# A change to a kernel

A Trainium2 kernel in Tile. Each change is traced through the code before it is run; then its result is given, and at the end why.

## The inputs

From the reference program:

~~~python
D_MODEL = 1024
BATCH = 1
SEQ = 512
DEPTH = 1
CHUNK = 64
EPS = 1e-6
D_MIX = D_MODEL
D_A = D_MIX // 2
A_HEADS = 4
A_HEAD_DIM = D_A // A_HEADS
GMLP_BLOCK = 128
D_B = D_MIX - D_A
B_HEADS = 4
B_KEY_DIM = D_B // B_HEADS
B_VAL_DIM = D_B // B_HEADS
D_BK = B_HEADS * B_KEY_DIM
D_BV = B_HEADS * B_VAL_DIM
D_IN = 2 * D_A + 2 * D_BK + 2 * D_BV
N_GROUPS = 4
EXPERTS_PER_GROUP = 8
N_EXPERTS = N_GROUPS * EXPERTS_PER_GROUP
TOP_K_IN_GROUP = 2
D_EXPERT = D_MODEL // 2
MOE_BLOCK = 256
DEPTH_2 = 2
N_MIXERS = 4
CONV_WIDTH = 3
CONV_DIM = D_MODEL
DIL_WINDOWS = (128, 512, 2048)
DIL_RATES = (1, 4, 16)
DIL_HEADS = 8
DIL_HEAD_DIM = D_MODEL // DIL_HEADS
DIL_DIM = DIL_HEADS * DIL_HEAD_DIM
SWA_HALF = 128
SWA_Q_HEADS = 16
SWA_KV_HEADS = 4
SWA_HEAD_DIM = 64
SWA_DIM = SWA_Q_HEADS * SWA_HEAD_DIM
DIFF_HEADS = 8
DIFF_HEAD_DIM = D_MODEL // (2 * DIFF_HEADS)
DIFF_DIM = DIFF_HEADS * 2 * DIFF_HEAD_DIM
Q_BLOCK = 128
ROPE_THETA = 10000.0
NORM_EPS = 1e-6
SUBLN_EPS = 1e-5
def setup_inputs(seed=0):
    out = dict(first_inputs(seed))
    for name, value in second_inputs(seed + 1).items():
        if name != "x":
            out[name + "_2"] = value
    return out
def setup_inputs(seed=0):
    import zlib
    import numpy as np
    out = dict(_drawn_inputs(seed))
    spreads = {}
    factors = {'gmlp_v_gain': 2.936,
     'hgrn_lower_bounds': 4.022,
     'b_group_router': 6.424,
     'b_expert_router': 3.454,
     'norm_g_2': 5.666,
     'final_g_2': 2.822}
    for name, (base, spread) in spreads.items():
        noise = np.random.default_rng([zlib.crc32(name.encode()), seed]).standard_normal(out[name].shape)
        drawn = base * np.exp(spread * noise) if base else spread * noise
        out[name] = __import__('jax').numpy.asarray(drawn.astype(out[name].dtype))
    for name, factor in factors.items():
        out[name] = (out[name] * factor).astype(out[name].dtype)
    return out
~~~

## The kernel

This version passes the check below. Parts that the changes do not touch are left out, as marked.

~~~python
from collections import deque
from functools import partial
from contextlib import ExitStack
import concourse.bass as bass
import concourse.tile as tile
from concourse import mybir
from concourse._compat import with_exitstack
F32 = mybir.dt.float32
F32R = mybir.dt.float32r
BF = mybir.dt.bfloat16
I32 = mybir.dt.int32
AF = mybir.ActivationFunctionType
OP = mybir.AluOpType
AX = mybir.AxisListType
PSUM = bass.MemoryType.PSUM
S, D = 512, 1024
KT = D // 128
NT = S // 128
NE, NG, EPG = 32, 4, 8
CAP = 64
NEXTRA = 8
NPAIR = NE // 2
HEADS = 8
EPS = 1e-6
BIG = 1.0e6
NEG = -1.0e30
SLOTS = 21
@with_exitstack
def kernel_body(
# ... lines 30 to 32 left out
    w_out, norm2_gain, w_group_router, b_group_router, w_expert_router, b_expert_router,
    w_gate, w_up, w_down, final_gain, c_2, norm_g_2, w_mod_2, b_mod_2, conv_w_in_2, conv_k_2,
    conv_w_out_2, dil_w_in_2, dil_w_out_2, final_g_2, rope_cos, rope_sin, out,
    dbg=None,
):
    nc = tc.nc
    V, A, P, T = nc.vector, nc.scalar, nc.gpsimd, nc.tensor
    dbg = dbg or {}
    cp = ctx.enter_context(tc.tile_pool(name="const", bufs=1))
    wp = ctx.enter_context(tc.tile_pool(name="big", bufs=SLOTS))
    sp = ctx.enter_context(tc.tile_pool(name="small", bufs=2))
    pp = ctx.enter_context(tc.tile_pool(name="psum", bufs=8, space=PSUM))
    ctx.enter_context(tc.manual_schedule())
    live = [0]
    def W(shape, dt=F32, name="w"):
        live[0] += 1
        return wp.tile(shape, dt, tag="w", name=name)
    def free(*ts):
        live[0] -= len(ts)
    def bank(shape=(128, 512), name="ps"):
        return pp.tile(list(shape), F32, tag="b", name=name)
    def mm(o, l, r, start, stop):
        T.matmul(o, l, r, start=start, stop=stop)
    specs = []
    loaded, parts, wlive = {}, {}, [0]
    at = {"load": 0, "split": 0, "taken": 0, "reserve": 2, "ahead": 2, "depth": 2, "most": SLOTS}
    def want(src, shape, cut=True):
        specs.append((src, shape, cut))
        return len(specs) - 1
    def emit_load():
        j = at["load"]
        src, shape, _ = specs[j]
        loaded[j] = W(shape, name="ld")
        wlive[0] += 0 if specs[j][2] else 1
        nc.sync.dma_start(loaded[j], src)
        at["load"] = j + 1
    def emit_split(cuts=1):
        j = at["split"]
        while at["load"] <= j:
            emit_load()
        _, shape, cut = specs[j]
        at["split"] = j + 1
        if cut:
            raw = loaded.pop(j)
            hi = W(shape, F32R, name="hi")
            lo = W(shape, F32R, name="lo")
            parts[j] = (hi, lo)
            n = shape[1] // cuts
            for a in range(cuts):
                r = slice(a * n, (a + 1) * n)
                A.activation(hi[:, r], raw[:, r], AF.Copy)
                V.tensor_tensor(lo[:, r], raw[:, r], hi[:, r].bitcast(F32), op=OP.subtract)
                if a == cuts - 1:
                    free(raw)
                yield
    def pump():
        while (at["load"] < len(specs) and at["load"] - at["split"] < at["depth"]
               and live[0] < SLOTS - at["reserve"] and wlive[0] < at["most"]):
            emit_load()
    def presplit():
        j = at["split"]
        if j < at["load"] and j < at["taken"] + at["ahead"] and live[0] < SLOTS - 1 and specs[j][2]:
            for _ in emit_split():
                pass
    def get(j):
        while at["split"] <= j:
            for _ in emit_split():
                pass
        at["taken"] = j + 1
        return parts.pop(j) if specs[j][2] else loaded.pop(j)
    side, back = deque(), deque()
    def step(queue):
        while queue:
            try:
                next(queue[0])
                return
            except StopIteration:
                queue.popleft()
    def drain(queue=side):
        while queue:
            step(queue)
    def feat_spec(src, c0):
        return want(src[:, c0:c0 + 256].rearrange("(k p) f -> p k f", p=128), [128, 8, 256])
    def tok_spec(src, c0, order=(0, 1)):
        return [want(src[a * 512:(a + 1) * 512, c0:c0 + 512].rearrange("(k p) f -> p k f", p=128),
                     [128, 4, 512]) for a in order]
    xr = x[0].rearrange("(t p) d -> p t d", p=128)
    h = cp.tile([128, NT, D], F32, name="h")
# ... lines 121 to 129 left out
    for t in range(NT):
        nc.sync.dma_start(h[:, t, :], xr[:, t, :])
        if t == 0:
            nc.sync.dma_start(g1[:, 0, :], norm1_gain[0:1, :].to_broadcast([128, D]))
            emit_load()
    ident = cp.tile([128, 128], F32, name="ident")
    ones = cp.tile([128, 128], F32, name="ones")
    jp = cp.tile([128, 128], F32, name="jp")
    P.iota(jp, pattern=[[1, 128]], base=0, channel_multiplier=-1, allow_small_or_imprecise_dtypes=True)
    V.tensor_scalar(ident, jp, 0.0, None, op0=OP.is_equal)
    mhalf = cp.tile([128, 8], F32, name="mhalf")
    V.memset(mhalf, -0.5)
    def rstd(out, ss, n, eps, w):
        P.tensor_scalar(out, ss, 1.0 / n, eps, op0=OP.mult, op1=OP.add)
        P.tensor_tensor(out, out, mhalf[:, :w], op=OP.pow)
    class Split:
        def __init__(self):
            self.t = {}
        def quad(self, a):
            if a not in self.t:
                self.t[a] = [W([128, 4, 512], F32R, name=n) for n in ("ah", "al")]
            return self.t[a]
        def __getitem__(self, k):
            hi, lo = self.quad(k // 4)
            return hi[:, k % 4, :], lo[:, k % 4, :]
        def free(self):
            for t in self.t.values():
                free(*t)
    def sumsq(t, src, out, junk):
        if t % 4 == 2:
            V.scalar_tensor_tensor(junk[:, 1, :], src, 1.0, src, op0=OP.mult, op1=OP.mult, accum_out=out)
        else:
            A.activation(junk[:, 0, :], src, AF.Square, accum_out=out)
    def turn_split(dst, half, t, src):
        pt = bank()
        c = slice(t * 128, (t + 1) * 128)
        for k in range(4):
            T.transpose(pt[:, k * 128:(k + 1) * 128], src[:, k * 128:(k + 1) * 128], ident)
        p3 = pt.rearrange("p (k s) -> p k s", k=4)
        hi, lo = dst.quad(half)
        A.activation(hi[:, :, c], p3, AF.Copy)
        V.tensor_tensor(lo[:, :, c], p3, hi[:, :, c].bitcast(F32), op=OP.subtract)
    LB, NB2, BS, NGC, BM, CK, CC = 0, 8, 16, 20, 36, 84, 108
    NROW = 116
    rows = cp.tile([NROW, 128], F32, name="rows")
    cols = cp.tile([128, NROW], F32, name="cols")
    ph = ExitStack()
    hp_ = ph.enter_context(tc.tile_pool(name="phase1", bufs=1))
    smask = hp_.tile([128, 512], F32, name="smask")
    cm_f = hp_.tile([128, 128], F32, name="cm_f")
    cmask = hp_.tile([128, 128], I32, name="cmask")
    sv = hp_.tile([128, 4, 2, 4], F32, name="sv")
    so = hp_.tile([128, 4, 4, 2], F32, name="so")
    dec = hp_.tile([128, 4, 8], F32, name="dec")
    lbt = hp_.tile([128, 6, 4], F32, name="lbt")
    lb, oml = lbt[:, 0, :], lbt[:, 1, :]
    RUN = 6
    def run_group(ps, terms, first=True, last=True):
        terms = list(terms)
        for n, (l, r) in enumerate(terms):
            mm(ps, l, r, first and n == 0, last and n == len(terms) - 1)
            if n % RUN == RUN - 1:
                yield
    def passes(pairs):
        for lh, ll, rh, rl in pairs:
            yield lh, rh
            yield lh, rl
            yield ll, rh
    def feat_job(j, act, evac, m0):
        hi, lo = get(j)
        for m in range(2):
            ps = bank()
            c = slice(m * 128, (m + 1) * 128)
            yield from run_group(ps, passes(
                (hi[:, k, c], lo[:, k, c], *act[k]) for k in range(KT)))
            evac(m0 + m, ps)
        free(hi, lo)
    def half_pass(ps, w, act, t, a, first, last):
        c = slice(t * 128, (t + 1) * 128)
        return run_group(ps, passes(
            (act[4 * a + k][0][:, c], act[4 * a + k][1][:, c], w[0][:, k, :], w[1][:, k, :])
            for k in range(4)), first, last)
    def tok_job(js, act, evac, order=(0, 1)):
        ps = {}
        for n, a in enumerate(order):
            w = get(js[n])
            for t in range(NT):
                if n == 0:
                    ps[t] = bank()
                yield from half_pass(ps[t], w, act, t, a, n == 0, n == 1)
                if n == 1:
                    evac(t, ps[t])
            free(*w)
    def tile_job(js, act, evac, order=(0, 1)):
        wts = [get(j) for j in js]
        for t in range(NT):
            ps = bank()
            for n, a in enumerate(order):
                yield from half_pass(ps, wts[n], act, t, a, n == 0, n == 1)
            evac(t, ps)
        free(*[b for w in wts for b in w])
    def drive(gen, every=2, back_every=2):
        n = 0
        for _ in gen:
            n += 1
            pump()
            presplit()
            if n % every == 0:
                step(side)
            if n % back_every == 0:
                step(back)
    mods = {}
    def mod_task(l, eng):
        acc = W([128, 2, D], name="acc")
        m = cp.tile([128, 24], F32, name=f"mod{l}")
        wms = deque()
        todo = [(part, n) for part in range(3) for n in range(4)]
        def load(part, n):
            wm = W([128, 2, D], name="wm")
            eng.dma_start(wm, w_mod_2[l, n * 256:(n + 1) * 256, part * D:(part + 1) * D]
                          .rearrange("(k p) f -> p k f", p=128))
            wms.append(wm)
        load(*todo[0])
        for i, (part, n) in enumerate(todo):
            if i + 1 < len(todo):
                load(*todo[i + 1])
            yield
            wm = wms.popleft()
            dst = acc[:, part % 2, :]
            for k in range(2):
                s = cs[:, 2 * n + k:2 * n + k + 1]
                if n + k == 0:
                    V.tensor_scalar(dst, wm[:, k, :], s, None, op0=OP.mult)
                else:
                    V.scalar_tensor_tensor(dst, wm[:, k, :], s, dst, op0=OP.mult, op1=OP.add)
                yield
            free(wm)
            if n == 3:
                for _ in range(3):
                    yield
                pc = bank()
                for j in range(8):
                    mm(pc[:, j:j + 1], dst[:, j * 128:(j + 1) * 128], ones[:, 0:1], True, True)
                b = BM + 24 * l + 8 * part
                V.tensor_tensor(m[:, 8 * part:8 * part + 8], pc[:, :8], cols[:, b:b + 8], op=OP.add)
                yield
        V.scalar_tensor_tensor(m[:, 8:16], m[:, 8:16], 1.0, cols[:, NGC + 8 * l:NGC + 8 * l + 8],
                               op0=OP.add, op1=OP.mult)
        mods[l] = (m[:, 0:8], m[:, 8:16], m[:, 16:24])
        free(acc)
        yield
    def gate_rows(l, gb):
        for a in range(2):
            pt = bank()
            for k in range(4):
                T.transpose(pt[:, k * 128:(k + 1) * 128], mods[l][2][:, 4 * a + k:4 * a + k + 1].to_broadcast([128, 128]), ident)
            A.activation(gb[:, a * 512:(a + 1) * 512], pt, AF.Copy)
    cs = cp.tile([128, 8], F32, name="cs")
    xs = [W([128, 2, D], name="xs") for _ in range(2)]
    junk = W([128, 2, D], name="junk")
    ss1 = cp.tile([128, 8], F32, name="ss1")
    nT = Split()
    def norm1(t):
        x_t = xs[t // 2][:, t % 2, :]
        sumsq(t, h[:, t, :], ss1[:, t:t + 1], junk)
        rstd(ss1[:, 4 + t:5 + t], ss1[:, t:t + 1], D, EPS, 1)
        V.scalar_tensor_tensor(x_t, h[:, t, :], ss1[:, 4 + t:5 + t], g1[:, 0, :], op0=OP.mult, op1=OP.mult)
    def turn1(t):
        for half in range(2):
            turn_split(nT, half, t, xs[t // 2][:, t % 2, half * 512:(half + 1) * 512])
    for pos, n, ap in (
            [(LB, 8, hgrn_lower_bounds.rearrange("l (r c) -> (l r) c", c=128)),
# ... lines 302 to 305 left out
            + [(CK, 24, conv_k_2[0].rearrange("j (r c) -> (j r) c", c=128)),
               (CC, 8, c_2[0].rearrange("(r c) -> r c", c=128))]):
        nc.sync.dma_start(rows[pos:pos + n, :], ap)
    rowg = W([128, 4, 512], name="rowg")
    ws = rowg[:, 2, :].rearrange("p (g j) -> p g j", g=4)
    wsT = rowg[:, 3, :].rearrange("p (g j) -> p g j", g=4)
    nc.sync.dma_start(rowg[:, 0, :], gmlp_v_gain[0:1, :].to_broadcast([128, 512]))
    nc.sync.dma_start(rowg[:, 1, :], hgrn_out_gain[0:1, :].to_broadcast([128, 512]))
    nc.sync.dma_start(ws, gmlp_w_s[0].rearrange("g i j -> i g j"))
    pump()
    norm1(0)
    turn1(0)
    norm1(1)
    for _ in emit_split(2):
        pass
    turn1(1)
    at["ahead"] = 0
    def start():
        for t in range(2, NT):
# ... lines 325 to 337 left out
        V.tensor_scalar(cm_f, jp, 0.0, None, op0=OP.is_ge)
# ... lines 339 to 358 left out
    IV = W([128, 4, 512], name="iv")
    def ev_i(t, ps):
        A.activation(IV[:, t, :], ps, AF.Copy)
    drive(tok_job(j_i, nT, ev_i), every=1)
    drain()
    free(*xs, junk, g1)
    HA, HB = {}, {}
    HO = W([128, 4, 512], name="ho")
    def ev_f(m, ps):
        F, K = HA[m // 2][:, m % 2, :], HA[m // 2][:, 2 + m % 2, :]
        A.activation(F, ps, AF.Sigmoid)
        V.tensor_scalar(F, F, oml[:, m:m + 1], lb[:, m:m + 1], op0=OP.mult, op1=OP.add)
        V.tensor_scalar(K, F, -1.0, 1.0, op0=OP.mult, op1=OP.add)
    def ev_q(m, ps):
        Q = HB[m // 2][:, m % 2, :]
        A.activation(Q, ps, AF.Sigmoid)
        V.tensor_tensor(Q, ps, Q, op=OP.mult)
    def ch(ap):
        return ap.rearrange("p (c s) -> p c s", s=64)
    hgrn_done = []
    def hgrn(a):
# ... lines 380 to 401 left out
        for _ in range(8):
# ... lines 403 to 405 left out
        SC, KDT = ([hd[:, i + l, :] for l in range(2)] for i in (0, 2))
        ST = W([128, 2, 8, 128], name="st")
# ... lines 408 to 439 left out
        for l in range(2):
# ... lines 441 to 455 left out
            sq = sp.tile([128, 512], F32, name="sq", tag="sq")
# ... lines 457 to 469 left out
    GV = W([128, 4, 512], name="gv")
    def ev_v(t, ps):
        gv = GV[:, t, :]
        A.activation(gv, ps, AF.Gelu)
        sq = sp.tile([128, 512], F32, name="sq", tag="sq")
        A.activation(sq, gv, AF.Square)
        V.tensor_reduce(sv[:, t, 0, :], sq.rearrange("p (g e) -> p g e", e=128), axis=AX.X, op=OP.add)
        rstd(sv[:, t, 1, :], sv[:, t, 0, :], 128, EPS, 4)
        g3 = gv.rearrange("p (g e) -> p g e", e=128)
        V.tensor_tensor(g3, g3, sv[:, t, 1, :, None].to_broadcast([128, 4, 128]), op=OP.mult)
        V.tensor_tensor(gv, gv, rowg[:, 0, :], op=OP.mult)
    drive(tok_job(j_v, nT, ev_v), every=1)
    MX = W([128, 4, 512], name="mx")
    def gmlp_mix():
        for n in range(4):
            pm = bank()
            for g in range(4):
                c = slice(g * 128, (g + 1) * 128)
                mm(pm[:, c], wsT[:, g, :], GV[:, n, c], True, True)
            V.tensor_tensor(MX[:, n, :].rearrange("p (g e) -> p g e", e=128),
                            pm.rearrange("p (g e) -> p g e", e=128),
                            cols[:, BS:BS + 4, None].to_broadcast([128, 4, 128]), op=OP.add)
            yield
        free(GV)
    side.append(gmlp_mix())
    cT = Split()
    def ev_g(t, ps):
        while len(hgrn_done) < 2:
            step(side)
        sg = sp.tile([128, 512], F32, name="sg", tag="sg")
        A.activation(sg, ps, AF.Sigmoid)
        V.tensor_tensor(sg, sg, ps, op=OP.mult)
        V.tensor_tensor(sg, sg, rowg[:, 1, :], op=OP.mult)
        V.tensor_tensor(HO[:, t, :], HO[:, t, :], sg, op=OP.mult)
    drive(tok_job(j_g, nT, ev_g))
    free(IV)
    def cat_b():
        yield
        yield
        for t in range(NT):
            turn_split(cT, 1, t, HO[:, t, :])
            yield
        free(HO)
    side.append(cat_b())
    def cat_a(t):
        yield
        turn_split(cT, 0, t, MX[:, t, :])
        yield
    def ev_u(t, ps):
        gu = sp.tile([128, 512], F32, name="gu", tag="sg")
        A.activation(gu, ps, AF.Gelu)
        V.tensor_tensor(MX[:, t, :], MX[:, t, :], gu, op=OP.mult)
        side.append(cat_a(t))
    drive(tok_job(j_u, nT, ev_u), every=1)
# ... lines 524 to 536 left out
    def moe_get(j):
        at["split"] = at["taken"] = j + 1
        while at["load"] <= j:
            emit_load()
        return loaded.pop(j)
    ph.close()
    ph = ExitStack()
    rp = ph.enter_context(tc.tile_pool(name="phase2", bufs=1))
    def small(shape, name, dt=F32):
        return rp.tile(shape, dt, name=name)
# ... lines 547 to 549 left out
    P.iota(io32, pattern=[[0, NT], [1, NE]], base=0, channel_multiplier=0, allow_small_or_imprecise_dtypes=True)
# ... lines 551 to 553 left out
    P.iota(io256, pattern=[[1, 256]], base=0, channel_multiplier=0, allow_small_or_imprecise_dtypes=True)
    pcol = small([128, NPAIR + NEXTRA], "pcol", F32)
    P.iota(pcol, pattern=[[128, NPAIR + NEXTRA]], base=0, channel_multiplier=1, allow_small_or_imprecise_dtypes=True)
# ... lines 557 to 559 left out
    V.tensor_scalar(tri_b, jp, 0.0, None, op0=OP.is_gt)
# ... lines 561 to 566 left out
    hH = [W([128, 2, D], F32R, name="hH") for _ in range(2)]
    hL = [W([128, 2, D], F32R, name="hL") for _ in range(2)]
    ss2 = small([128, 3, NT], "ss2")
    lg = small([128, NT, NG + NE], "lg")
    def route_half(t, a):
        c = slice(a * 512, (a + 1) * 512)
        sq = sp.tile([128, 512], F32, name="sq", tag="sq")
        A.activation(sq, h[:, t, c], AF.Square, accum_out=ss2[:, a, t:t + 1])
        pt = bank()
        for k in range(4):
            T.transpose(pt[:, k * 128:(k + 1) * 128], h[:, t, (4 * a + k) * 128:(4 * a + k + 1) * 128], ident)
        nr = sp.tile([128, 4, 128], F32, name="nr", tag="sg")
# ... lines 579 to 594 left out
    def split_in(t):
        r = ss2[:, 2, t:t + 1]
        H = hH[t // 2][:, t % 2, :]
        A.activation(H, h[:, t, :], AF.Copy, scale=r)
        V.scalar_tensor_tensor(hL[t // 2][:, t % 2, :], h[:, t, :], r, H.bitcast(F32), op0=OP.mult, op1=OP.subtract)
    def ev_o(a):
        def ev(t, ps):
            c = slice(a * 512, (a + 1) * 512)
            V.tensor_tensor(h[:, t, c], h[:, t, c], ps, op=OP.add)
            side.append(route_half(t, a))
        return ev
    at["depth"], at["reserve"], at["most"] = 30, 4, 8
    drive(tok_job(j_o[0], cT, ev_o(0), (1, 0)), every=1)
# ... lines 608 to 610 left out
    drive(tile_job(j_o[1], cT, ev_o(1), (1, 0)), every=1)
# ... lines 612 to 616 left out
    drain()
    def bc(ap, shape):
        return ap.to_broadcast(shape)
    gl = lg[:, :, 0:NG]
# ... lines 621 to 624 left out
    ga, gb = small([128, NT, NG], "ga"), small([128, NT, NG], "gb")
    ea, eb = small([128, NT, NE], "ea"), small([128, NT, NE], "eb")
    on1 = [small([128, NT, NE], f"on{c}") for c in range(2)]
    mb = small([128, NT, NE], "mb", BF)
    def first_max(src, n, io, m, idx, oh, tmp):
        V.tensor_reduce(m, src, axis=AX.X, op=OP.max)
        V.tensor_tensor(tmp, src, bc(m[:, :, None], [128, NT, n]), op=OP.is_equal)
        V.scalar_tensor_tensor(tmp, tmp, -100.0, io, op0=OP.mult, op1=OP.add)
        V.tensor_reduce(idx, tmp, axis=AX.X, op=OP.min)
        V.tensor_tensor(oh, io100, bc(idx[:, :, None], [128, NT, n]), op=OP.is_equal) if n == NE else \
            V.tensor_tensor(oh, io100[:, :, :NG], bc(idx[:, :, None], [128, NT, n]), op=OP.is_equal)
# ... lines 636 to 646 left out
    V.tensor_tensor(mb, on1[0], on1[1], op=OP.add)
# ... lines 648 to 663 left out
    V.tensor_tensor(sl, sl, rk, op=OP.add)
    V.tensor_scalar(ov, rk, float(CAP), BIG, op0=OP.is_ge, op1=OP.mult)
    V.tensor_tensor(sl, sl, ov, op=OP.add)
    V.tensor_reduce(gs, gb, axis=AX.X, op=OP.add)
    V.tensor_tensor(tq, mx[:, 1, :], mx[:, 0, :], op=OP.subtract)
    A.activation(w2, tq, AF.Exp)
    V.tensor_scalar(w1, w2, 1.0, None, op0=OP.add)
    V.tensor_tensor(w1, w1, gs, op=OP.mult)
    V.reciprocal(w1, w1)
    V.tensor_tensor(w2, w2, w1, op=OP.mult)
    RW = W([128, 4, 512], name="RW")
    def rows_of(n, src):
        pt = bank()
        for t in range(NT):
            T.transpose(pt[:, t * 128:(t + 1) * 128], bc(src[:, t:t + 1], [128, 128]), ident)
        if n % 2:
            A.activation(RW[:, n, :], pt, AF.Copy)
        else:
            V.tensor_copy(RW[:, n, :], pt)
    for n, src in enumerate((sl[:, 0, :], sl[:, 1, :], w1, w2)):
        rows_of(n, src)
    at["reserve"], at["most"] = 0, 12
    pump()
    XT, OT, OHT = {}, {}, {}
    wsl = small([128, 2, NPAIR + NEXTRA], "wsl")
    s256 = small([128, 2, NT], "s256")
    def gather(q, codes=None):
        V.tensor_scalar(s256, sl if codes is None else codes, -256.0 * q, None, op0=OP.add)
        og = W([128, 2, NT, 256], F32R, name="og")
        ohr = og[:, 0]
        for t in range(NT):
            V.tensor_scalar(og[:, 1, t, :], io256, s256[:, 0, t:t + 1], None, op0=OP.is_equal)
            V.scalar_tensor_tensor(ohr[:, t, :], io256, s256[:, 1, t:t + 1], og[:, 1, t, :].bitcast(F32),
                                   op0=OP.is_equal, op1=OP.add)
        XT[q] = W([128, KT, 256], name="XT")
        for k in range(KT):
            px = bank()
            n = 0
            for t in range(NT):
                for src in (hH, hL):
                    mm(px[:, :256], src[t // 2][:, t % 2, k * 128:(k + 1) * 128], ohr[:, t, :], n == 0, n == 7)
                    n += 1
            A.activation(XT[q][:, k, :], px[:, :256], AF.Copy, scale=n2c[:, k:k + 1])
        free(og)
    def two_half(ps, lhs, ws, n):
        for k in range(n):
            for e in range(2):
                mm(ps[64 * e:64 * e + 64], lhs(e, k), ws[e, k // 4][:, k % 4, :], k == 0, k == n - 1)
    def pair(p, fetch, between, last=False, drop=False):
        X = XT[p // 2]
        off = (p % 2) * 128
        ms = W([128, 4, 512], name="ms")
        sil, ht = ms[:, 0, :], ms[:, 1, :]
        tmp = sp.tile([128, 512], F32, name="tmp", tag="sq")
        oht = sp.tile([128, 512], F32R, name="oht", tag="sg")
        pc = pcol[:, p:p + 1]
        V.tensor_scalar(tmp, RW[:, 0, :], pc, None, op0=OP.is_equal)
        V.scalar_tensor_tensor(oht, RW[:, 1, :], pc, tmp, op0=OP.is_equal, op1=OP.add)
        for c in range(2):
            V.scalar_tensor_tensor(tmp, RW[:, c, :], pc, RW[:, 2 + c, :], op0=OP.is_equal, op1=OP.mult,
                                   accum_out=wsl[:, c, p:p + 1])
        V.tensor_tensor(wsl[:, 0, p:p + 1], wsl[:, 0, p:p + 1], wsl[:, 1, p:p + 1], op=OP.add)
        def wfree(ws):
            wlive[0] -= len(ws)
            free(*ws.values())
            ws.clear()
            pump()
        pg, pu = bank(), bank()
        for n, ps in enumerate((pg, pu)):
            for a in range(2):
                ws = {(e, 0): fetch(n, e, a) for e in range(2)}
                for k in range(4):
                    for e in range(2):
                        mm(ps[64 * e:64 * e + 64], X[:, 4 * a + k, off + 64 * e:off + 64 * e + 64],
                           ws[e, 0][:, k, :], a + k == 0, 4 * a + k == 7)
                wfree(ws)
        if drop:
            free(X)
        A.activation(sil, pg, AF.Silu)
        V.tensor_tensor(sil, sil, pu, op=OP.mult)
        between()
        pt = bank()
        for k in range(4):
            T.transpose(pt[:, k * 128:(k + 1) * 128], sil[:, k * 128:(k + 1) * 128], ident)
        A.activation(ht, pt, AF.Copy)
        free(ms)
        O = W([128, 2, D], F32R, name="O")
        OT[p] = (O[:, 0, :], O[:, 1, :], O)
        OHT[p] = oht
        for a in range(2):
            po = bank()
            c = slice(a * 512, (a + 1) * 512)
            ws = {(e, 0): fetch(2, e, a) for e in range(2)}
            two_half(po, lambda e, k: ht[:, k * 128 + 64 * e:k * 128 + 64 * e + 64], ws, 4)
            wfree(ws)
            A.activation(OT[p][0][:, c], po, AF.Copy, scale=wsl[:, 0, p:p + 1])
            V.scalar_tensor_tensor(OT[p][1][:, c], po, wsl[:, 0, p:p + 1], O[:, 0, c].bitcast(F32),
                                   op0=OP.mult, op1=OP.subtract)
            if last:
                combine(p, (a,))
    def combine(p, halves=(0, 1)):
        for t in range(NT):
            for a in halves:
                c = slice(a * 512, (a + 1) * 512)
                pb = bank()
                for n in range(2):
                    mm(pb, OHT[p][:, t * 128:(t + 1) * 128], OT[p][n][:, c], n == 0, n == 1)
                V.tensor_tensor(h[:, t, c], h[:, t, c], pb, op=OP.add)
        if halves[-1] == 1:
            free(OT[p][2])
    def static(p):
        return lambda n, e, a: moe_get(jd[2 * p + e, a] if n == 2 else (jg, ju)[n][2 * p + e, a])
    xb, xe = small([128, 4, NE], "xb"), small([1, 16, NE], "xe")
    xi, xj = small([1, 17], "xi", I32), small([1, 16], "xj")
    xbas = small([128, 2, NT], "xbas")
    def count_more():
        V.tensor_scalar(xb[:, 0, :], cnt, float(CAP), None, op0=OP.is_gt)
        for n in range(2, S // CAP):
            V.scalar_tensor_tensor(xb[:, 0, :], cnt, float(CAP * n), xb[:, 0, :], op0=OP.is_gt, op1=OP.add)
        V.tensor_tensor_scan(xb[:, 1, :], ones[:, :NE], xb[:, 0, :], 0.0, op0=OP.mult, op1=OP.add)
        V.tensor_tensor(xb[:, 2, :], xb[:, 1, :], xb[:, 0, :], op=OP.subtract)
        V.tensor_tensor(xe, xb[0:1, 1:2, :].to_broadcast([1, 16, NE]), io256[0:1, 0:16, None].to_broadcast([1, 16, NE]),
                        op=OP.is_le)
        V.tensor_reduce(xj, xe, axis=AX.X, op=OP.add)
        V.tensor_scalar(xi[:, 0:16], xj, float(NE - 1), None, op0=OP.min)
        V.tensor_copy(xi[:, 16:17], xb[0:1, 1, NE - 1:NE])
        return nc.values_load(xi[0:1, 16:17], min_val=0, max_val=16)
    def dynamic(j):
        ex = [nc.sync.value_load(xi[0:1, 2 * j + e:2 * j + e + 1], min_val=0, max_val=NE - 1) for e in range(2)]
        def fetch(n, e, a):
            t = W([128, 4, 512], name="wx")
            wlive[0] += 1
            src = (w_gate, w_up, w_down)[n][0, bass.ds(ex[e], 1)]
            src = src[:, :, a * 512:(a + 1) * 512] if n == 2 else src[:, a * 512:(a + 1) * 512, :]
            nc.sync.dma_start(t, src.rearrange("o (k q) f -> q (o k) f", q=128))
            return t
        return fetch
    def more_codes():
        for c in range(2):
            V.tensor_tensor(eb, on1[c], xb[:, 2:3, :].to_broadcast([128, NT, NE]), op=OP.mult)
            V.tensor_reduce(xbas[:, c, :], eb, axis=AX.X, op=OP.add)
        V.tensor_scalar(xbas, xbas, float(CAP), CAP * (NE - 1.0), op0=OP.mult, op1=OP.add)
        V.tensor_tensor(xbas, xbas, rk, op=OP.add)
        V.tensor_scalar(ov, rk, float(CAP), -BIG, op0=OP.is_lt, op1=OP.mult)
        V.tensor_tensor(xbas, xbas, ov, op=OP.add)
        for c in range(2):
            rows_of(c, xbas[:, c, :])
    def more(j):
        gather(NPAIR // 2 + j // 2, xbas)
        pair(NPAIR + j, dynamic(j), lambda: None, True, True)
    gather(0)
    n_more = None
    for p in range(NPAIR):
        def between():
            if p:
                combine(p - 1)
            if p % 2 and p < NPAIR - 1:
                gather(p // 2 + 1)
        pair(p, static(p), between, p == NPAIR - 1, p % 2)
        at["most"] = 10
        if p == 0:
            n_more = count_more()
    at["most"] = 0
    with tc.If(n_more > 0):
        more_codes()
        more(0)
    with tc.If(n_more > 2):
        for j in range(1, NEXTRA):
            with tc.If(n_more > 2 * j):
                more(j)
    at["most"] = 10
    free(*hL, *hH, RW)
    ph.close()
    ph = ctx.enter_context(ExitStack())
    rp = ph.enter_context(tc.tile_pool(name="phase3", bufs=1))
    if "h2" in dbg:
        nc.sync.dma_start(dbg["h2"].rearrange("(t p) d -> p t d", p=128), h)
    def load_row(src):
        t = W([128, 2, D], name="row")
        nc.scalar.dma_start(t[:, 0, :], src.to_broadcast([128, D]))
        return t
    ci = conv_w_in_2[0]
    j_c = [[feat_spec(ci, g * D + 256 * j) for g in (1, 2, 0, 3)] for j in range(4)]
    j_co = [tok_spec(conv_w_out_2[0], 512 * a) for a in range(2)]
    di = dil_w_in_2[0]
    j_d = [[feat_spec(di, g * D + 256 * hp) for g in (3, 4, 5, 0, 1, 2, 6, 7)] for hp in range(4)]
    j_do = [tok_spec(dil_w_out_2[0], 512 * a) for a in range(2)]
    def norm_part(t, xs2, junk, ss, fg=None):
        c = h[:, t, :]
        if fg is not None:
            sumsq(t, c, ss[:, 0, t:t + 1], junk)
            rstd(ss[:, 1, t:t + 1], ss[:, 0, t:t + 1], D, EPS, 1)
            V.scalar_tensor_tensor(c, c, ss[:, 1, t:t + 1], fg[:, 0, :], op0=OP.mult, op1=OP.mult)
        sumsq(t + 1, c, ss[:, 2, t:t + 1], junk)
        rstd(ss[:, 3, t:t + 1], ss[:, 2, t:t + 1], D, EPS, 1)
        V.tensor_scalar(xs2[t // 2][:, t % 2, :], c, ss[:, 3, t:t + 1], None, op0=OP.mult)
    def norm_evac(l, banks, dst, order=False):
        sh, sc, _ = mods[l]
        for k in range(KT):
            val = sp.tile([128, 512], F32, name="sq", tag="sq")
            src, out_ = banks[k], val
            if order:
                src = src.rearrange("p (i c) -> p c i", c=4)
                out_ = val.rearrange("p (c i) -> p c i", c=4)
            hi, lo = dst[k]
            A.activation(out_, src, AF.Identity, bias=sh[:, k:k + 1], scale=sc[:, k:k + 1])
            if k % 2:
                A.activation(hi, val, AF.Copy)
            else:
                V.tensor_copy(hi, val)
            V.tensor_tensor(lo, val, hi.bitcast(F32), op=OP.subtract)
    def transposes(t, xs2, banks, ks):
        for k in ks:
            T.transpose(banks[k][:, t * 128:(t + 1) * 128], xs2[t // 2][:, t % 2, k * 128:(k + 1) * 128], ident)
    at.update(ahead=2, depth=2, reserve=2, most=SLOTS)
    pump()
    fg = load_row(final_gain[None, :])
    xs = [W([128, 2, D], name="xs") for _ in range(2)]
    junk = W([128, 2, D], name="junk")
    ssx = rp.tile([128, 4, NT], F32, name="ssx")
    banks = [bank(name="tb") for _ in range(KT)]
    for t in range(NT):
        norm_part(t, xs, junk, ssx, fg)
        transposes(t, xs, banks, range(KT))
    if "x2" in dbg:
        nc.sync.dma_start(dbg["x2"].rearrange("(t p) d -> p t d", p=128), h)
    free(*xs, junk, fg)
    hT = Split()
    norm_evac(0, banks, hT)
    yT = Split()
    back.append(mod_task(1, P))
    consts2 = {}
    def mask_task():
        rope = rp.tile([128, 4, 512], F32, name="rope")
        nc.scalar.dma_start(rope[:, 0, :], rope_cos)
        nc.scalar.dma_start(rope[:, 1, :], rope_sin)
        msk = rope[:, 2:4, :].bitcast(BF).rearrange("p a (b f) -> p (a b) f", b=2)
        for c in range(4):
            md = sp.tile([128, 512], F32, name="md", tag="sg")
            P.iota(md.rearrange("p (c j) -> p c j", c=4), pattern=[[-1, 4], [-4, 128]], base=c,
                   channel_multiplier=4, allow_small_or_imprecise_dtypes=True)
            V.tensor_tensor(md, md, md, op=OP.mult)
            V.tensor_scalar(msk[:, c, :], md, 4096.0, NEG, op0=OP.is_gt, op1=OP.mult)
            yield
        m2k = rp.tile([128, 256], F32, name="m2k")
        V.tensor_tensor(m2k[:, 0:128], jp, jp, op=OP.mult)
        V.tensor_scalar(m2k[:, 0:128], m2k[:, 0:128], 4096.0, NEG, op0=OP.is_gt, op1=OP.mult)
        md = sp.tile([128, 512], F32, name="md", tag="sg")
        mi = md[:, 0:128].bitcast(I32)
        V.tensor_scalar(mi, jp, 0.25, None, op0=OP.mult)
# ... lines 914 to 917 left out
        yield
    back.append(mask_task())
    CV = {}
    def ev_conv(j, g):
        def ev(m, ps):
# ... lines 923 to 927 left out
            if g == 0:
                A.activation(cv, ps, AF.Copy)
            elif g == 1:
                V.tensor_tensor(t, ps, cv, op=OP.mult)
                V.tensor_scalar(cv, t, ck[1], None, op0=OP.mult)
                V.scalar_tensor_tensor(cv[:, 1:], t[:, :511], ck[0], cv[:, 1:], op0=OP.mult, op1=OP.add)
                V.scalar_tensor_tensor(cv[:, :511], t[:, 1:], ck[2], cv[:, :511], op0=OP.mult, op1=OP.add)
            elif g == 2:
                V.tensor_tensor(cv, ps, cv, op=OP.mult)
            else:
                A.activation(t, ps, AF.Silu)
                V.tensor_tensor(cv, cv, t, op=OP.mult)
                hi, lo = yT[k]
                A.activation(hi, cv, AF.Copy)
                V.tensor_tensor(lo, cv, hi.bitcast(F32), op=OP.subtract)
                if m == 1:
                    free(CV[j])
        return ev
    for j in range(4):
        for g in range(4):
            drive(feat_job(j_c[j][g], hT, ev_conv(j, g), 0), every=2)
    drain()
    hT.free()
    def gated(l, gb):
        gate_rows(l, gb)
        def add(t, a, ps):
            c = slice(a * 512, (a + 1) * 512)
            tm = sp.tile([128, 512], F32, name="sg", tag="sg")
            V.tensor_tensor(tm, ps, gb[:, c], op=OP.mult)
            V.tensor_tensor(h[:, t, c], h[:, t, c], tm, op=OP.add)
        return add
    xs = [W([128, 2, D], name="xs") for _ in range(2)]
    junk = W([128, 2, D], name="junk")
    gb0 = W([128, 2, D], name="gb")
    add0 = gated(0, gb0[:, 0, :])
    def ev_co(a, t, ps):
        add0(t, a, ps)
        if a == 1:
            norm_part(t, xs, junk, ssx)
    for a in range(2):
        drive(tile_job(j_co[a], yT, partial(ev_co, a)))
    yT.free()
    free(gb0)
    if "conv" in dbg:
        nc.sync.dma_start(dbg["conv"].rearrange("(t p) d -> p t d", p=128), h)
    banks = [bank(name="tb") for _ in range(KT)]
    for t in range(NT):
        transposes(t, xs, banks, range(KT))
    free(*xs, junk)
    hT = Split()
    norm_evac(1, banks, hT, True)
    rope, msk, m2k = consts2["m"]
    yT = Split()
    QK, ZV = {}, {}
    SCALE = 128.0 ** -0.5
    def ev_rope(hp, g, kq):
        def ev(m, ps):
            dst = QK[hp, g][:, 2 * kq + m, :]
            sw = sp.tile([128, 512], F32, name="sq", tag="sq")
            A.activation(sw[0:64], ps[64:128], AF.Copy)
            A.activation(sw[64:128], ps[0:64], AF.Copy)
            V.tensor_tensor(dst, ps, rope[:, 0, :], op=OP.mult)
            P.tensor_tensor(sw, sw, rope[:, 1, :], op=OP.mult)
            V.tensor_tensor(dst, dst, sw, op=OP.add)
        return ev
    def v_job(hp):
        hi, lo = get(j_d[hp][6])
        v = ZV[hp][:, 2:4, :].rearrange("p a (b f) -> p (a b) f", b=2)
        for t in range(NT):
            ps = bank()
            c = slice(t * 128, (t + 1) * 128)
            yield from run_group(ps[:, :256], passes(
                (hT[k][0][:, c], hT[k][1][:, c], hi[:, k, :], lo[:, k, :])
                for k in range(KT)))
            A.activation(v[:, t, :], ps[:, :256], AF.Copy)
        free(hi, lo)
    def ev_z(hp):
        def ev(m, ps):
            A.activation(ZV[hp][:, m, :], ps, AF.Silu)
        return ev
    st8 = rp.tile([128, 2, 8], F32, name="st8")
    def attend(hp, m):
# ... lines 1010 to 1012 left out
        v = ZV[hp][:, 2:4, :].rearrange("p a (b f) -> p (a b) f", b=2)[:, :, m * 128:(m + 1) * 128]
        at_ = W([128, 2, 1024], name="at")
        pT = W([128, 4, 512], name="pT")
        def score(c):
            cs_ = slice(c * 128, (c + 1) * 128)
            s1, s2 = bank(), bank()
            mm(s1, q[0][:, cs_], k_[0], True, True)
            for g in (1, 2):
                mm(s2[:, (g - 1) * 128:g * 128], q[g][:, cs_], k_[g][:, cs_], True, True)
# ... lines 1022 to 1031 left out
        def turn(c):
            pt = bank()
            for j in range(4):
                T.transpose(pt[:, j * 128:(j + 1) * 128], at_[:, c % 2, j * 128:(j + 1) * 128], ident)
            A.activation(pT[:, :, c * 128:(c + 1) * 128], pt.rearrange("p (j s) -> p j s", j=4), AF.Copy)
# ... lines 1037 to 1049 left out
        y = sp.tile([128, 512], F32, name="sq", tag="sq")
        V.tensor_tensor(y.rearrange("p (i c) -> p c i", c=4), po.rearrange("p (c i) -> p c i", c=4),
                        ZV[hp][:, m, :].rearrange("p (c i) -> p c i", c=4), op=OP.mult)
        hi, lo = yT[kk]
        A.activation(hi, y, AF.Copy)
        V.tensor_tensor(lo, y, hi.bitcast(F32), op=OP.subtract)
# ... lines 1056 to 1066 left out
        drive(v_job(hp), every=2)
        drive(feat_job(j_d[hp][7], hT, ev_z(hp), 0), every=2)
# ... lines 1069 to 1074 left out
    junk = W([128, 2, D], name="junk")
    ot = [W([128, 2, D], name="ot") for _ in range(2)]
    ssf = rp.tile([128, 2, NT], F32, name="ssf")
    outr = out[0].rearrange("(t p) d -> p t d", p=128)
    def ev_do(a, t, ps):
        add1(t, a, ps)
        if a == 1:
            c = h[:, t, :]
            sumsq(t, c, ssf[:, 0, t:t + 1], junk)
            rstd(ssf[:, 1, t:t + 1], ssf[:, 0, t:t + 1], D, EPS, 1)
            V.scalar_tensor_tensor(ot[t // 2][:, t % 2, :], c, ssf[:, 1, t:t + 1], fg2[:, 0, :],
                                   op0=OP.mult, op1=OP.mult)
            nc.sync.dma_start(outr[:, t, :], ot[t // 2][:, t % 2, :])
# ... lines 1088 to 1091 left out
_INS = ['x', 'norm1_gain', 'w_in', 'gmlp_v_gain', 'gmlp_w_s', 'gmlp_b_s', 'hgrn_lower_bounds',
# ... lines 1093 to 1096 left out
def _rope_tables():
    import numpy as np
    inv = np.float32(10000.0) ** (-np.arange(0, 128, 2, dtype=np.float32) / np.float32(128))
    ang = np.arange(S, dtype=np.float32)[:, None] * inv[None, :].astype(np.float32)
    order = np.arange(S).reshape(128, 4).T.reshape(-1)
    c, s = np.cos(ang)[order].T, np.sin(ang)[order].T
    return (np.ascontiguousarray(np.concatenate([c, c], 0), np.float32),
            np.ascontiguousarray(np.concatenate([-s, s], 0), np.float32))
def kernel(**inputs):
# ... lines 1106 to 1113 left out
    for name, a in given.items():
        arrays[f"in_{name}_dram"] = a
        args.append(nc.dram_tensor(f"in_{name}_dram", a.shape, mybir.dt.from_np(a.dtype),
                                   kind="ExternalInput").ap())
    args.append(nc.dram_tensor("out_0_dram", (1, S, D), F32, kind="ExternalOutput").ap())
# ... lines 1119 to 1123 left out
~~~

## The check

Each version is built for the chip and then run in the instruction-level simulator with its race detector on. The run must end, and the outputs must be finite and agree with the reference within bounds. A version can fail by a data race, a semaphore race, a deadlock, NaN or inf, wrong values, a read of memory that it has not written, or a refusal by the build. The simulator fills memory that was never written with NaN and refuses most reads of bytes that still belong to an earlier tile. Tile gives a tile its slot at its first write; tiles of one tag take their slots in the order in which the code first writes them, while other ready work may be reordered; a deadlock over slots is found when the kernel is built. The race detector takes semaphore waits and drains, with what follows from them, as order. Queue order serves between TensorE's matmuls and transposes, except in the row-tile case below; on another engine it does not order a compute instruction's write after an earlier compute instruction's read, whatever the distance. It also counts as data races, when nothing orders them, two engines on one PSUM bank and 32-partition quadrant, reads included; two matmuls from different row tiles of one tiling mode into one bank and quadrant; and two Pool instructions in which different Q7 cores both read or both write the same 16 partitions, the cores being counted from each operand's start partition. A wait on an engine's compute instruction covers its earlier compute instructions. Most reads of SBUF or PSUM bytes last written under another tensor's name are refused, padding included.

## Change 1, to the kernel above

~~~diff
--- before.py
+++ after.py
@@ -160,15 +160,19 @@
             V.scalar_tensor_tensor(junk[:, 1, :], src, 1.0, src, op0=OP.mult, op1=OP.mult, accum_out=out)
         else:
             A.activation(junk[:, 0, :], src, AF.Square, accum_out=out)
-    def turn_split(dst, half, t, src):
+    def turn_split(dst, half, t, src, order=False):
         pt = bank()
-        c = slice(t * 128, (t + 1) * 128)
         for k in range(4):
             T.transpose(pt[:, k * 128:(k + 1) * 128], src[:, k * 128:(k + 1) * 128], ident)
-        p3 = pt.rearrange("p (k s) -> p k s", k=4)
         hi, lo = dst.quad(half)
-        A.activation(hi[:, :, c], p3, AF.Copy)
-        V.tensor_tensor(lo[:, :, c], p3, hi[:, :, c].bitcast(F32), op=OP.subtract)
+        if order:
+            p3 = pt.rearrange("p (k i c) -> p k c i", k=4, c=4)
+            hi, lo = (a.rearrange("p k (c i) -> p k c i", c=4)[:, :, :, 32 * t:32 * t + 32] for a in (hi, lo))
+        else:
+            p3 = pt.rearrange("p (k s) -> p k s", k=4)
+            hi, lo = (a[:, :, t * 128:(t + 1) * 128] for a in (hi, lo))
+        A.activation(hi, p3, AF.Copy)
+        V.tensor_tensor(lo, p3, hi.bitcast(F32), op=OP.subtract)
     LB, NB2, BS, NGC, BM, CK, CC = 0, 8, 16, 20, 36, 84, 108
     NROW = 116
     rows = cp.tile([NROW, 128], F32, name="rows")
@@ -278,12 +282,16 @@
         mods[l] = (m[:, 0:8], m[:, 8:16], m[:, 16:24])
         free(acc)
         yield
-    def gate_rows(l, gb):
+    def bc_row(vec, dst):
         for a in range(2):
             pt = bank()
             for k in range(4):
-                T.transpose(pt[:, k * 128:(k + 1) * 128], mods[l][2][:, 4 * a + k:4 * a + k + 1].to_broadcast([128, 128]), ident)
-            A.activation(gb[:, a * 512:(a + 1) * 512], pt, AF.Copy)
+                T.transpose(pt[:, k * 128:(k + 1) * 128], vec[:, 4 * a + k:4 * a + k + 1].to_broadcast([128, 128]), ident)
+            A.activation(dst[:, a * 512:(a + 1) * 512], pt, AF.Copy)
+    def load_row(src):
+        t = W([128, 2, D], name="row")
+        nc.scalar.dma_start(t[:, 0, :], src.to_broadcast([128, D]))
+        return t
     cs = cp.tile([128, 8], F32, name="cs")
     xs = [W([128, 2, D], name="xs") for _ in range(2)]
     junk = W([128, 2, D], name="junk")
@@ -724,10 +732,10 @@
                                    accum_out=wsl[:, c, p:p + 1])
         V.tensor_tensor(wsl[:, 0, p:p + 1], wsl[:, 0, p:p + 1], wsl[:, 1, p:p + 1], op=OP.add)
         def wfree(ws):
-            wlive[0] -= len(ws)
-            free(*ws.values())
-            ws.clear()
-            pump()
+            if p < NPAIR:
+                wlive[0] -= len(ws)
+                free(*ws.values())
+                pump()
         pg, pu = bank(), bank()
         for n, ps in enumerate((pg, pu)):
             for a in range(2):
@@ -787,18 +795,6 @@
         V.tensor_reduce(xj, xe, axis=AX.X, op=OP.add)
         V.tensor_scalar(xi[:, 0:16], xj, float(NE - 1), None, op0=OP.min)
         V.tensor_copy(xi[:, 16:17], xb[0:1, 1, NE - 1:NE])
-        return nc.values_load(xi[0:1, 16:17], min_val=0, max_val=16)
-    def dynamic(j):
-        ex = [nc.sync.value_load(xi[0:1, 2 * j + e:2 * j + e + 1], min_val=0, max_val=NE - 1) for e in range(2)]
-        def fetch(n, e, a):
-            t = W([128, 4, 512], name="wx")
-            wlive[0] += 1
-            src = (w_gate, w_up, w_down)[n][0, bass.ds(ex[e], 1)]
-            src = src[:, :, a * 512:(a + 1) * 512] if n == 2 else src[:, a * 512:(a + 1) * 512, :]
-            nc.sync.dma_start(t, src.rearrange("o (k q) f -> q (o k) f", q=128))
-            return t
-        return fetch
-    def more_codes():
         for c in range(2):
             V.tensor_tensor(eb, on1[c], xb[:, 2:3, :].to_broadcast([128, NT, NE]), op=OP.mult)
             V.tensor_reduce(xbas[:, c, :], eb, axis=AX.X, op=OP.add)
@@ -806,11 +802,23 @@
         V.tensor_tensor(xbas, xbas, rk, op=OP.add)
         V.tensor_scalar(ov, rk, float(CAP), -BIG, op0=OP.is_lt, op1=OP.mult)
         V.tensor_tensor(xbas, xbas, ov, op=OP.add)
-        for c in range(2):
-            rows_of(c, xbas[:, c, :])
+        return nc.values_load(xi[0:1, 16:17], min_val=0, max_val=16)
+    def dynamic(j):
+        ex = [nc.sync.value_load(xi[0:1, 2 * j + e:2 * j + e + 1], min_val=0, max_val=NE - 1) for e in range(2)]
+        bufs = deque(W([128, 4, 512], name="wx") for _ in range(8))
+        def fetch(n, e, a):
+            t = bufs[0]
+            bufs.rotate(-1)
+            src = (w_gate, w_up, w_down)[n][0, bass.ds(ex[e], 1)]
+            src = src[:, :, a * 512:(a + 1) * 512] if n == 2 else src[:, a * 512:(a + 1) * 512, :]
+            nc.sync.dma_start(t, src.rearrange("o (k q) f -> q (o k) f", q=128))
+            return t
+        return fetch, lambda: free(*bufs)
     def more(j):
         gather(NPAIR // 2 + j // 2, xbas)
-        pair(NPAIR + j, dynamic(j), lambda: None, True, True)
+        fetch, done = dynamic(j)
+        pair(NPAIR + j, fetch, lambda: None, True, True)
+        done()
     gather(0)
     n_more = None
     for p in range(NPAIR):
@@ -823,9 +831,14 @@
         at["most"] = 10
         if p == 0:
             n_more = count_more()
+            fg = load_row(final_gain[None, :])
+            mrow = W([128, 2, D], name="mrow")
+        elif p < 3:
+            bc_row(mods[0][2 - p], mrow[:, p - 1, :])
     at["most"] = 0
     with tc.If(n_more > 0):
-        more_codes()
+        for c in range(2):
+            rows_of(c, xbas[:, c, :])
         more(0)
     with tc.If(n_more > 2):
         for j in range(1, NEXTRA):
@@ -838,58 +851,49 @@
     rp = ph.enter_context(tc.tile_pool(name="phase3", bufs=1))
     if "h2" in dbg:
         nc.sync.dma_start(dbg["h2"].rearrange("(t p) d -> p t d", p=128), h)
-    def load_row(src):
-        t = W([128, 2, D], name="row")
-        nc.scalar.dma_start(t[:, 0, :], src.to_broadcast([128, D]))
-        return t
     ci = conv_w_in_2[0]
     j_c = [[feat_spec(ci, g * D + 256 * j) for g in (1, 2, 0, 3)] for j in range(4)]
     j_co = [tok_spec(conv_w_out_2[0], 512 * a) for a in range(2)]
     di = dil_w_in_2[0]
     j_d = [[feat_spec(di, g * D + 256 * hp) for g in (3, 4, 5, 0, 1, 2, 6, 7)] for hp in range(4)]
     j_do = [tok_spec(dil_w_out_2[0], 512 * a) for a in range(2)]
-    def norm_part(t, xs2, junk, ss, fg=None):
+    def norm_in(t, x_t, ss, mrow, fg=None, xg=None):
         c = h[:, t, :]
+        s = ss[:, t, :]
+        sq = sp.tile([128, 2, 512], BF, name="sq", tag="sq").rearrange("p a b -> p (a b)")
+        A.activation(sq, c, AF.Square, accum_out=s[:, 0:1])
+        src = c
+        r = s[:, 2:3]
+        rstd(r, s[:, 0:1], D, EPS, 1)
         if fg is not None:
-            sumsq(t, c, ss[:, 0, t:t + 1], junk)
-            rstd(ss[:, 1, t:t + 1], ss[:, 0, t:t + 1], D, EPS, 1)
-            V.scalar_tensor_tensor(c, c, ss[:, 1, t:t + 1], fg[:, 0, :], op0=OP.mult, op1=OP.mult)
-        sumsq(t + 1, c, ss[:, 2, t:t + 1], junk)
-        rstd(ss[:, 3, t:t + 1], ss[:, 2, t:t + 1], D, EPS, 1)
-        V.tensor_scalar(xs2[t // 2][:, t % 2, :], c, ss[:, 3, t:t + 1], None, op0=OP.mult)
-    def norm_evac(l, banks, dst, order=False):
-        sh, sc, _ = mods[l]
-        for k in range(KT):
-            val = sp.tile([128, 512], F32, name="sq", tag="sq")
-            src, out_ = banks[k], val
-            if order:
-                src = src.rearrange("p (i c) -> p c i", c=4)
-                out_ = val.rearrange("p (c i) -> p c i", c=4)
-            hi, lo = dst[k]
-            A.activation(out_, src, AF.Identity, bias=sh[:, k:k + 1], scale=sc[:, k:k + 1])
-            if k % 2:
-                A.activation(hi, val, AF.Copy)
-            else:
-                V.tensor_copy(hi, val)
-            V.tensor_tensor(lo, val, hi.bitcast(F32), op=OP.subtract)
-    def transposes(t, xs2, banks, ks):
-        for k in ks:
-            T.transpose(banks[k][:, t * 128:(t + 1) * 128], xs2[t // 2][:, t % 2, k * 128:(k + 1) * 128], ident)
+            (P if t % 2 else V).tensor_tensor(xg, c, fg[:, 0, :], op=OP.mult)
+            sq = sp.tile([128, 2, 512], BF, name="sq", tag="sq").rearrange("p a b -> p (a b)")
+            A.activation(sq, xg, AF.Square, accum_out=s[:, 1:2])
+            P.tensor_tensor(s[:, 3:4], r, r, op=OP.mult)
+            P.tensor_tensor(s[:, 1:2], s[:, 1:2], s[:, 3:4], op=OP.mult)
+            rstd(s[:, 3:4], s[:, 1:2], D, EPS, 1)
+            P.tensor_tensor(s[:, 3:4], s[:, 3:4], r, op=OP.mult)
+            A.activation(c, xg, AF.Copy, scale=r)
+            src, r = xg, s[:, 3:4]
+        V.scalar_tensor_tensor(x_t, src, r, mrow[:, 0, :], op0=OP.mult, op1=OP.mult)
+        V.tensor_tensor(x_t, x_t, mrow[:, 1, :], op=OP.add)
     at.update(ahead=2, depth=2, reserve=2, most=SLOTS)
     pump()
-    fg = load_row(final_gain[None, :])
     xs = [W([128, 2, D], name="xs") for _ in range(2)]
-    junk = W([128, 2, D], name="junk")
-    ssx = rp.tile([128, 4, NT], F32, name="ssx")
-    banks = [bank(name="tb") for _ in range(KT)]
+    xg = [W([128, 2, D], name="xg") for _ in range(2)]
+    ssx = rp.tile([128, NT, 4], F32, name="ssx")
+    hT = Split()
+    def turn_in(t, order=False):
+        for half in range(2):
+            turn_split(hT, half, t, xs[t // 2][:, t % 2, half * 512:(half + 1) * 512], order)
     for t in range(NT):
-        norm_part(t, xs, junk, ssx, fg)
-        transposes(t, xs, banks, range(KT))
+        norm_in(t, xs[t // 2][:, t % 2, :], ssx, mrow, fg, xg[t // 2][:, t % 2, :])
+        if t:
+            turn_in(t - 1)
+    turn_in(NT - 1)
     if "x2" in dbg:
         nc.sync.dma_start(dbg["x2"].rearrange("(t p) d -> p t d", p=128), h)
-    free(*xs, junk, fg)
-    hT = Split()
-    norm_evac(0, banks, hT)
+    free(*xs, *xg, fg, mrow)
     yT = Split()
     back.append(mod_task(1, P))
     consts2 = {}
@@ -949,7 +953,7 @@
     drain()
     hT.free()
     def gated(l, gb):
-        gate_rows(l, gb)
+        bc_row(mods[l][2], gb)
         def add(t, a, ps):
             c = slice(a * 512, (a + 1) * 512)
             tm = sp.tile([128, 512], F32, name="sg", tag="sg")
@@ -957,25 +961,28 @@
             V.tensor_tensor(h[:, t, c], h[:, t, c], tm, op=OP.add)
         return add
     xs = [W([128, 2, D], name="xs") for _ in range(2)]
-    junk = W([128, 2, D], name="junk")
     gb0 = W([128, 2, D], name="gb")
+    mrow = W([128, 2, D], name="mrow")
     add0 = gated(0, gb0[:, 0, :])
+    for n in range(2):
+        bc_row(mods[1][1 - n], mrow[:, n, :])
+    hT = Split()
+    def turn_late(t):
+        yield
+        turn_in(t, True)
+        yield
     def ev_co(a, t, ps):
         add0(t, a, ps)
         if a == 1:
-            norm_part(t, xs, junk, ssx)
+            norm_in(t, xs[t // 2][:, t % 2, :], ssx, mrow)
+            side.append(turn_late(t))
     for a in range(2):
-        drive(tile_job(j_co[a], yT, partial(ev_co, a)))
+        drive(tile_job(j_co[a], yT, partial(ev_co, a)), every=1)
     yT.free()
-    free(gb0)
+    drain()
+    free(gb0, mrow, *xs)
     if "conv" in dbg:
         nc.sync.dma_start(dbg["conv"].rearrange("(t p) d -> p t d", p=128), h)
-    banks = [bank(name="tb") for _ in range(KT)]
-    for t in range(NT):
-        transposes(t, xs, banks, range(KT))
-    free(*xs, junk)
-    hT = Split()
-    norm_evac(1, banks, hT, True)
     rope, msk, m2k = consts2["m"]
     yT = Split()
     QK, ZV = {}, {}
~~~

### Trace

1. Hunks in order.
- `turn_split` gains `order`, giving 3 free dims over one bank and the hi/lo quads.
- `gate_rows` becomes `bc_row`; `load_row` moves up.
- `wfree` acts only for `p < NPAIR`, and `ws.clear()` goes.
- `more_codes` arithmetic (`eb`, `xbas`, `ov`) moves into `count_more`; `dynamic` rotates 8 "w" tiles.
- After pairs 0, 1 and 2: `fg`, `mrow` and two `bc_row` calls.
- `rows_of` moves into the If.
- `norm_part`, `norm_evac` and `transposes` become `norm_in` plus `turn_in`. `ssx` is now [128, NT, 4], and `sq` is bf16 in tag "sq".
- Conv output: `mrow` from `mods[1]`, an early `hT`, `turn_late` on `side`, `every=1`.

2. Is the permuted index map right? The old code sent token 4I+c to column c*128+I. The new p3 is "p (k i c) -> p k c i", so token s=4i+c of tile t goes to `[:, :, c, 32*t + i]`, column c*128+32t+i. Token 128t+4i+c has I=32t+i, which agrees. For t=0 the i range is 0..31 and for t=3 it is 96..127. The four tiles cover all 512 columns.

3. Are the patterns legal? The source in PSUM has counts 4, 4, 32 with steps 128, 1, 4; the destination steps are 512, 128, 1. That is three free dims. The Trainium skill, on DVE scalar operands, describes the two-tensor layout as three 3-D patterns, and its SBUF page keeps partitions out of the step pairs, so three fit. Only one input, p3, is in PSUM. Both generator expressions evaluate `(hi, lo)` before rebinding.

4. `bc_row`: the transpose of a column broadcast over the free dim gives out[f, p] = vec[p], placed at (4a+k)*128+p, the feature order. At p=1, `mods[0][1]` (scale) goes to row 0; at p=2, `mods[0][0]` (shift) goes to row 1. Both rows are written before `norm_in`. Does `mods[0]` exist at p=1? No printed line from the first `gather` to the old `norm_evac(0, ...)` steps `back`, and that call read `mods[0]`, so the dictionary entry was already made.

5. Moved overflow codes. `xbas` needs `on1`, `xb`, `rk` and `ov`. `count_more` writes xb rows 0, 1 and 2 just above. `rk` and `on1` were still intact after the whole loop in the old order, so they are intact at p=0. `sl` has absorbed `ov` already, and the `RW` rows were made before. `rows_of` overwrites RW rows 0 and 1 only inside the If, after pair 15 has read them. The definitions of sl, rk and ov are left out; the printed in-place add of `ov` to `sl` uses them as distinct operands.

6. Rotating buffers. Twelve fetches over 8 tiles: fetches 0..7 use bufs 0..7 for gate and up, and fetches 8..11 reuse bufs 0..3 for down. Buf 0 was read by the gate matmuls, and Tile makes its new DMA wait for them. `done()` balances the eight W calls. Dropping `ws.clear()` alters no release: `XT[q]` entries were never deleted either, so releases do not hang on Python references.

7. Slots in the expert loop, 21 in all. End of pair 0: hH and hL 4, RW 1, XT 1, O 1, up to 12 weights, making 19; `fg` makes 20. `mrow` is first written after pair 1. In pair 1, `ms` is first written after the gate and up weights were consumed, with `wlive` down at 10: hH/hL/RW 5, fg 1, O 1, ms 1, weights 10, plus XT until its last matmul, at most 19. Middle odd pair in `between`: 7 fixed with fg and mrow, ms 1, weights 10, then og and XT after `combine` lets O go: 20. Even pair: 7+XT+O+ms+10 = 20. In the If the static weights are gone: 7+8+XT+ms+O = 18. All fit.

8. `norm_in` arithmetic with fg: r = rstd(c), xg = c·fg, s1 = sum(xg²)·r², s3 = rstd(s1)·r, h = xg·r, x_t = xg·s3·scale + shift. This equals the two successive norms. Every column of `s` is written before it is read: 0 and 1 by `accum_out`, 2 by the first rstd, 3 by r·r. Does the bf16 `sq` spoil the sum? The activation-table page has the accumulator add the fp32 results, and `accum_out` is F32. The tile is 2 KiB, like the tag's others. Odd t puts the multiply on Pool, from SBUF only, all operands starting at partition 0. The overwrite of `c` by ScalarE follows Vector or Pool reads of it, and Tile supplies those waits.

9. Is `mods[1]` ready before `bc_row(mods[1][1 - n], ...)`? A feat_job has 24 terms per m, 4 yields each, so 8 yields and 4 back steps. Sixteen jobs give 64 steps. `mod_task` yields 12·3 + 3·4 + 1 = 49 times and sets `mods[1]` before the last; `mask_task` has five more printed, 54. Both are done in time.

10. Slots in the conv output, the tightest place. Start of job 1: yT 4, gb 1, mrow 1, job weights 4, raw loads 2; `live` also counts xs 2, total 14. Yield 1 presplits (15), yield 2 loads and presplits (17), yield 3 loads (18). Then `turn_in(0)` takes four quads: `live` = 22, above 21. Is this a deadlock?

11. The counter only throttles; a slot is taken at first write. At `turn_in(0)`, xs[1] is unwritten: yT 4, gb, mrow, xs[0], job 4, split-ahead 4, raw 2, hT 4 = 21 exactly. xs[1] is first written by `norm_in(2)`. Each t has 4 yields and `every=1`; `turn_late(1)` yields once, then turns at the second yield of t=2, before evac 2. So the last read of xs[0] is issued before xs[1] asks, and its slot passes over. With `live` at 22, `pump` and `presplit` both refuse. Step 10's 22 is therefore a count, not an occupation, with zero spare.

12. Closures `hT` and `xs` in `turn_in` are read at call time. The new `hT = Split()` precedes the turns, and `drain()` precedes `free(... *xs)`. `yT` is rebound later. Each pt has one reader at a time, since Tile serializes engines on a bank. `ev_do` still has `sumsq` and its own `junk`; `load_row` stays defined.

13. Weighing: no certain fault appears. The riskiest access is the first write of xs[1] with all 21 slots held; the `yield`/`turn_in(t, True)` order under `every=1` closes it. Next comes the three-dim Vector operand, closed by the 3-D layout. A pass is forecast; the remaining doubt is an unseen "w" tile still live in the conv output.

Verdict before the run: it passes the check (chance of passing: 77 in 100).

### Result

The version deadlocked.

~~~text
DeadlockException: Deadlock detected!
Tile og_5001 (needed by I-4998, BassTileConditionalBlock from kernel.py::843) is waiting for a slot of tag 'w' of pool 'big' (bufs=21); only 7 of that tag's slots are held (by RW_1893, hH_1412, hH_1413, hL_1414, hL_1415, mrow_2146, row_2144), but this control-flow block can't start until as many are free as its body uses.
If the tiles on a line above must be live at the same time, raise bufs= for their tag or give some of them another tag.
  line 1126, in kernel: with _tile.TileContext(nc) as tc:
~~~

## Trying a fix

The message stops the block of line 843, which by the hunk counts is `with tc.If(n_more > 2):`. Seven slots are held: two `hH`, two `hL`, `RW`, and `row_2144` (`fg`) and `mrow_2146`, which the change keeps across the blocks. Fourteen are free, and the body wants more. Step 7 counted one `more`. The block of `n_more > 0` also holds one `more`: `og`, `XT`, eight `wx`, `ms` and `O`, twelve tiles at most. It got past, since none of its tiles is held. The refused block holds seven such bodies, so its demand likely carries tiles over from one nested block to the next; before the change sixteen slots were free. A repair must bound each block by one `more`. Seven sibling blocks do so and keep the early rows and the rotation.

~~~diff
--- before.py
+++ after.py
@@ -841,8 +841,7 @@
             rows_of(c, xbas[:, c, :])
         more(0)
-    with tc.If(n_more > 2):
-        for j in range(1, NEXTRA):
-            with tc.If(n_more > 2 * j):
-                more(j)
+    for j in range(1, NEXTRA):
+        with tc.If(n_more > 2 * j):
+            more(j)
     at["most"] = 10
     free(*hL, *hH, RW)
~~~

Each sibling block now asks for at most the twelve tiles of one `more`, within the fourteen free, as the block that already got past did. The conditions are unchanged, because `n_more > 2 * j` implies `n_more > 2` for every j from 1. The new risk is that releases between siblings come too late. The larger doubt is a hidden second fault: step 11 leaves the conv output no spare slot. Chance of passing: 66 in 100.

The patched version passed the check.

The run confirms that one `more` per block fits beside the seven held slots; the patched version was not run on a chip. It does not show how the builder reached the larger demand. The patch cures the fault for the check and gives up the single outer test that skipped seven inner ones. "A repair must bound each block by one `more`" is too strong: making `fg` and `mrow` after the Ifs could also do, untried.

## Why change 1 failed

The deciding rule is, as the message puts it, that this control-flow block "can't start until as many are free as its body uses". Waiting could not help here, because none of the holders is released before the Ifs.

Before the change, `fg = load_row(...)` came after the Ifs and there was no `mrow`, so only five slots were held there, and each fetch made a fresh `wx` tile. The runs do not separate the two early rows from the rotating buffers as what tipped the count.

On a chip. The build stops while the instructions are being ordered, so no program exists and nothing reaches a chip.

The trace in hindsight. Step 7 went wrong: "In the If the static weights are gone: 7+8+XT+ms+O = 18. All fit." It took a running peak for one `more`, and never set the second If as a whole against the free slots, where `for j in range(1, NEXTRA)` calls `more(j)` seven times inside one outer block.

An If is scheduled as one discrete unit, so its demand had to be set against the slots free at entry. The printed code showed the loss from 16 to 14 and the eight rotating tiles per call; it does not show the exact demand.

Step 13 then ranked the first write of xs[1] as the riskiest access, with the conditional blocks absent from the ranking. That access, in the conv output with its count of 21, held: the patched version passed with those lines as they were.

To carry over. When a change keeps more pool tiles live across a Tile If, or creates tiles inside one, subtract the slots held at entry and compare the rest with what the whole body uses, repeated calls and nested Ifs included, rather than with a running peak of one call. That use is not the plain sum of the tiles made: before the change the seven calls of the second If made sixteen tiles each, and it started with sixteen slots free. Where that use cannot be counted from the code, treat the block as a risk.
